# A change to a kernel

A Trainium2 kernel in raw Bass. Each change is traced through the code before it is run; then its result is given, and at the end why.

## The inputs

From the reference program:

~~~python
D_MODEL = 1024
BATCH = 1
SEQ = 512
DEPTH = 2
DEC_BATCH = 8
DEC_SEQ = 4
PAST_LEN = 4096
PAGE_SIZE = 128
N_MIXERS = 2
N_A = (DEPTH + 1) // 2
N_B = DEPTH // 2
H_A = 8
DV_A = D_MODEL // H_A
DK_A = DV_A // 2
CHUNK_A = 64
IN_A = 2 * H_A * DK_A + 2 * D_MODEL + 2 * H_A
CONV_W = 3
D_FF = 4 * D_MODEL
N_MOD = 6
EPS = 1e-6
kernel_name = "mlstm_shortconv_hybrid_step"
_drawn_inputs = setup_inputs
def setup_inputs(seed: int = 0) -> dict:
    key = jax.random.key(seed)
    ks = jax.random.split(key, 24)
    def nrm(k, shape, s):
        return jax.random.normal(k, shape, jnp.float32) * s
    d = D_MODEL
    return {
        "x_prompt": nrm(ks[0], (BATCH, SEQ, d), 1.0),
        "x_sample": nrm(ks[1], (DEC_BATCH, DEC_SEQ, d), 1.0),
        "c_prompt": nrm(ks[2], (BATCH, d), 1.0),
        "c_sample": nrm(ks[3], (DEC_BATCH, d), 1.0),
        "state_mlstm_C": nrm(ks[4], (N_A, DEC_BATCH, H_A, DK_A, DV_A), DK_A ** -0.5),
        "state_mlstm_n": nrm(ks[5], (N_A, DEC_BATCH, H_A, DK_A), DK_A ** -0.5),
        "state_mlstm_m": nrm(ks[6], (N_A, DEC_BATCH, H_A), 1.0),
        "state_conv": nrm(ks[7], (N_B, DEC_BATCH, CONV_W - 1, d), 1.0),
        "ada_w": nrm(ks[8], (DEPTH, d, N_MOD * d), d ** -0.5),
        "ada_b": nrm(ks[9], (DEPTH, N_MOD * d), 0.02),
        "norm_g": 1.0 + nrm(ks[10], (DEPTH, 2, d), 0.02),
        "final_norm_g": 1.0 + nrm(ks[11], (d,), 0.02),
        "mlstm_w_in": nrm(ks[12], (N_A, d, IN_A), d ** -0.5),
        "mlstm_b_gates": jnp.concatenate([nrm(ks[13], (N_A, H_A), 0.1),
                                          3.0 + nrm(ks[14], (N_A, H_A), 0.1)], axis=-1),
        "mlstm_head_g": 1.0 + nrm(ks[15], (N_A, d), 0.02),
        "mlstm_w_out": nrm(ks[16], (N_A, d, d), d ** -0.5),
        "conv_w_in": nrm(ks[17], (N_B, d, 3 * d), d ** -0.5),
        "conv_w": nrm(ks[18], (N_B, CONV_W, d), CONV_W ** -0.5),
        "conv_w_out": nrm(ks[19], (N_B, d, d), d ** -0.5),
        "mlp_w_up": nrm(ks[20], (DEPTH, d, D_FF), d ** -0.5),
        "mlp_w_down": nrm(ks[21], (DEPTH, D_FF, d), D_FF ** -0.5),
    }
def setup_inputs(seed=0):
    import zlib
    import numpy as np
    out = dict(_drawn_inputs(seed))
    spreads = {}
    factors = {'final_norm_g': 2.752, 'mlstm_head_g': 6.181}
    for name, (base, spread) in spreads.items():
        noise = np.random.default_rng([zlib.crc32(name.encode()), seed]).standard_normal(out[name].shape)
        drawn = base * np.exp(spread * noise) if base else spread * noise
        out[name] = __import__('jax').numpy.asarray(drawn.astype(out[name].dtype))
    for name, factor in factors.items():
        out[name] = (out[name] * factor).astype(out[name].dtype)
    return out
~~~

## The kernel

This version passes the check below. Parts that the changes do not touch are left out, as marked.

~~~python
import concourse.bass as bass
from concourse import mybir
from contextlib import ExitStack
F32 = mybir.dt.float32
F32R = mybir.dt.float32r
ALU = mybir.AluOpType
ACT = mybir.ActivationFunctionType
AX = mybir.AxisListType
P = 128
D = 1024
KT = D // P
SEQ, SB, ST = 512, 8, 4
PH, SH = SEQ // 2, SB * ST // 2
HALF = PH + SH
TOK = 2 * HALF
NS = SB * ST
NSEQ = 1 + SB
H, DK, DV = 8, 64, 128
DVA = DV + 1
NJ = SEQ // P
# ... lines 21 to 26 left out
SLOTS, RAWS, ADAS, LEAD = 4, 2, 2, 3
NMOD = 6
# ... lines 29 to 35 left out
LAST_COL = HALF + PH - 1
T_QK, T_V, T_O, T_WOUT, T_MLP0, T_MLP0L, T_MLP0_LAST = 0, 8, 16, 24, 32, 48, 80
T_CG, T_XT, T_BG, T_COUT, T_MLP1, T_MLP1_LAST, T_END = 96, 104, 112, 120, 128, 176, 192
G_QK, G_V, G_O, G_WOUT, G_MLP0, G_MLP0L, G_MLP0_LAST = 0, 8, 16, 24, 32, 48, 80
G_CG, G_XT, G_BG, G_COUT, G_MLP1, G_MLP1_LAST = 96, 104, 112, 120, 128, 176
# ... lines 41 to 48 stand in the diff
X_NORM0, X_Y, X_NORM1, X_NORM2, X_NORM3 = 0, 8, 16, 24, 32
FAST = (T_MLP0L, T_MLP0L + 16, T_MLP0_LAST, T_MLP1 + 16, T_MLP1 + 32, T_MLP1_LAST)
FAST0 = 3
T_RAW4 = T_MLP0L
SQUARE_AT = {3: (0,), 4: (1, 2), 5: (3,), 6: (4,), 7: (5, 6)}
# ... lines 54 to 75 left out
        self.engine, self.sem, self.n = engine, sem, 0
    def link(self, ins):
        ins.then_inc(self.sem, 1)
        self.n += 1
        self.engine.wait_ge(self.sem, self.n)
def halves(ap):
    return ap.rearrange("p (h c) -> p h c", h=2)
def prompt(ap):
    return halves(ap)[:, :, 0:PH]
def sample(ap):
    return halves(ap)[:, :, PH:HALF]
# ... lines 87 to 90 left out
def build_program(nc, ins, outs):
    ctx = ExitStack()
    with ctx:
        base = (nc.sbuf_base + 63) // 64 * 64
        mark = {"at": base}
        def sb(name, shape, dt=F32, at=None):
            n = 4
            for s in shape[1:]:
                n *= s
            n = (n + 31) // 32 * 32
            if at is None:
                at = mark["at"]
                mark["at"] += n
            return nc.alloc_sbuf_tensor_at(name, shape, dt, offset=at)
# ... lines 105 to 110 left out
        ROW = TOK * 4
        at_x = region(KT * ROW)
        xT = sb("xT", [P, KT, TOK], at=at_x)
# ... lines 114 to 120 left out
        num_s = sb("num_s", [P, H // 4, DVA], at=at_s + 4096)
        qe = sb("qe", [P, H // 2, NS], at=at_s + 4096 + NUMB)
        Cfin = sb("Cfin", [P, H // 2, DVA], at=at_s + 4608 + NUMB)
        assert 4608 + 2 * SEQ * 4 + 3 * NUMB + 4 * (H // 2) * DVA <= KT * ROW
# ... lines 125 to 131 stand in the diff
        Hh = sb("Hh", [P, KT, TOK], F32R, at=at_h)
# ... lines 133 to 138 stand in the diff
        qs = sb("qs", [P, H // 2, NS], at=at_t)
        ks = sb("ks", [P, H // 2, NS], at=at_t + 512)
        tok = sb("tok", [P, 3, NJ, H], at=at_t + 1024)
        yrow = sb("yrow", [P, NJ, D], at=at_X)
        yrow_s = sb("yrow_s", [NS, D], at=at_X + NJ * D * 4)
        raw = sb("raw", [P, RAWS, KT, P])
        aring = sb("aring", [P, ADAS, 2, QW])
# ... lines 146 to 149 left out
        early0 = sb("early0", [P, 8, 2, QW], at=at_w)
        modT = sb("modT", [P, 2 * NMOD, KT, NSEQ])
        gain = sb("gain", [P, KT, NSEQ])
        par0 = sb("par0", [P, P])
# ... lines 154 to 156 left out
        cpad = sb("cpad", [P, KT, GW])
        at_row = region(D * 4)
        adaT = sb("adaT", [P, KT, GW], at=at_row)
# ... lines 160 to 179 left out
        samp = sb("samp", [P, KT, NS], at=at_n)
        acc = sb("acc", [P, TOK], at=at_n + ROW)
        xr = sb("xr", [P, TOK], at=at_n + 2 * ROW)
        hb = [sb(f"hb{i}", [P, TOK], at=at_n + (3 + i) * ROW) for i in range(2)]
# ... lines 184 to 195 left out
        at_f = region(2 * 4 * ROW + KT * ROW + NJ * H * DK * 4)
        qT = sb("qT", [P, H // 2, SEQ], at=at_f)
        kT = sb("kT", [P, H // 2, SEQ], at=at_f + 8192)
        Yh = sb("Yh", [P, KT, TOK], F32R, at=at_f)
# ... lines 200 to 205 stand in the diff
        rows = [rows_all[:, i, :] for i in range(6)]
        erow = sb("erow", [H, SEQ - P], at=at_f + 14 * ROW)
        gw = 8 * 40 * 4
        graw = sb("graw", [P, KT, 40], at=at_f + 14 * ROW)
        gh = sb("gh", [P, KT, 40], F32R, at=at_f + 14 * ROW + gw)
        gl = sb("gl", [P, KT, 40], F32R, at=at_f + 14 * ROW + 2 * gw)
# ... lines 212 to 226 left out
        XN = (None, (Yh, Yl), (Xh, Xl), (Xh, Xl))
# ... lines 228 to 243 left out
        B = ctx.enter_context(nc.psum_tensor("B", [P, 4, 512], F32))
        B4, B5, B7, B6 = [B[:, i, :] for i in range(4)]
        rstd = B[:, 1:3, 0:HALF]
        SUMS = 500
        ada_out = B4[:, 0:KT * GW]
        def ada_tile(a):
            if a >= QUADS * KT and a % 4 == 3:
                return free_l[:, 0:4, HALF:HALF + QW // 2].rearrange("p (r h) c -> p r h c", h=2)
            if a >= QUADS * KT:
                return aring2[:, a % 4]
            if a >= RING * KT:
# ... lines 255 to 261 stand in the diff
        edec = nc.dram_tensor("edec", [H, SEQ - P], F32, kind="Internal").ap()
        negm = nc.dram_tensor("negm", [H, SEQ], F32, kind="Internal").ap()
        s_raw = [sem(f"raw_in{i}") for i in range(RAWS)]
        s_early = [sem(f"early_in{i}") for i in range(ADA_RING)]
        s_ada = [sem(f"ada_in{i}") for i in range(ADAS)]
        s_ada2 = [sem(f"ada_late_in{i}") for i in range(4)]
        s_bat = sem("ada_batch_in")
        s_au = sem("ada_tile_used")
# ... lines 270 to 275 left out
        s_tr = sem("ada_turned")
        s_mod = sem("mod_ready")
        s_kx = sem("x_operand")
        s_hh = sem("norm_h")
        s_hhi = sem("norm_hi")
# ... lines 281 to 284 left out
        s_root = sem("rms_spread")
        s_sm, s_smh = sem("norm_sample"), sem("norm_sample_hi")
        s_acc = sem("squares_summed")
        s_v, s_a, s_p = sem("vector_chain"), sem("scalar_chain"), sem("gpsimd_chain")
        s_xin = [sem(f"x_in{i}") for i in range(NJ + 1)]
        s_xsq, s_hx = sem("x_squared"), sem("norm_0_full")
# ... lines 291 to 294 left out
        s_xt, s_xe, s_xst, s_xse = sem("x_turned"), sem("x_stored"), sem("xs_turned"), sem("xs_stored")
# ... lines 296 to 329 left out
        s_gn, s_xph, s_xp, s_xps, s_sc = sem("gain_ready"), sem("raw_x_high"), sem("raw_x"), sem("raw_x_samples"), sem("first_tiles_scaled")
# ... lines 331 to 370 left out
        def ada_fetch(queue, a):
            n, quad, k = ADA_ORDER[a // KT], a // 4 % 2, 2 * (a % 4)
            src = ins["ada_w"][n // NMOD].rearrange("(k p) n -> p k n", p=P)
            c = n % NMOD * D + QW * quad
            if a >= QUADS * KT and a % 4 == 3:
                for r in range(2):
                    queue.dma_start(ada_tile(a)[:, r], src[:, k + r, c:c + QW].rearrange("p (h c) -> p h c", h=2))\
                        .then_inc(s_ada2[3], 16)
                return
            queue.dma_start(ada_tile(a), src[:, k:k + 2, c:c + QW])\
                .then_inc(s_ada2[a % 4] if a >= QUADS * KT else s_ada2[a % ADAS] if a >= RING * KT else s_bat if a >= BATCH * KT else s_ada[a % ADAS] if a >= ADA_RING else s_early[a], 16)
        @block.sync
        def _(sp):
# ... lines 384 to 395 left out
            nc.sync.dma_start(crow[0:1, :], ins["c_prompt"]).then_inc(s_cin, 16)
            nc.sync.dma_start(crow[1:NSEQ, :], ins["c_sample"]).then_inc(s_cin, 16)
            for a in range(2):
                ada_fetch(nc.sync, a)
# ... lines 400 to 408 stand in the diff
            unit(T_V, w_in, D, order=range(3))
            nc.sync.dma_start(nrow[0:SB * H // 2, :], ins["state_mlstm_n"][0].rearrange("b (a h) d -> (b a) (h d)", h=2)).then_inc(s_nin, 16)
            def state_rows(c, a):
                return c.rearrange("b (a h) d e -> a (h d) b e", h=2)[a]
            sp.wait_ge(s_kx, X_NORM0 + KT)
# ... lines 414 to 424 left out
            for part in range(2):
                for k in range(4 * part, 4 * part + 4):
                    nc.sync.dma_start(xT[:, k, :], xspill[:, k * TOK:(k + 1) * TOK]).then_inc(s_back[part], 16)
# ... lines 428 to 470 left out
        def _(act):
            chain = Count(act, s_a)
            def hi(t, j=None, per=0):
                if t >= T_END:
                    return
                if fast_of(t) is not None:
                    hi_group(fast_of(t)[1], 0, t - fast_of(t)[1])
                    return
                raw_wait(act, t)
                if t >= SLOTS and fast_of(t - SLOTS) is not None:
                    v, u = fast_of(t - SLOTS)
                    act.wait_ge(s_pu, NP * (PAIRS * v + 3) + min(2 * (t - u - KT) + 2, NP))
                elif t >= SLOTS:
                    act.wait_ge(s_used, at(t - SLOTS + 1, j, per))
                else:
                    act.wait_ge(s_au, 8)
                nc.scalar.activation(wh[:, t % SLOTS], raw_of(t), ACT.Copy).then_inc(s_hi, 1)
# ... lines 488 to 562 left out
            def to_own(func):
                def evac(t, g, j, per_t, per_g):
# ... lines 565 to 571 left out
                    nc.scalar.activation(halves(dst[:, :]), slot(g), func).then_inc(s_ev, 1)
                return evac
            def to_v(t, g, j, per_t, per_g):
# ... lines 575 to 577 left out
                nc.scalar.activation(halves(stage[g % 2][:, :]), slot(g), ACT.Copy).then_inc(s_ev, 1)
            def to_qk(t, g, j, per_t, per_g):
# ... lines 580 to 582 left out
                nc.scalar.activation(dst_s[:, m % 4, :].rearrange("p (h c) -> p h c", h=2), slot(g)[:, :, PH:HALF], ACT.Copy).then_inc(s_dr, 1)
                nc.scalar.activation(dst[:, m % 4, :].rearrange("p (h c) -> p h c", h=2), slot(g)[:, :, 0:PH], ACT.Copy).then_inc(s_ev, 1)
            def to_u(t, g, j, per_t, per_g):
# ... lines 586 to 590 left out
                nc.scalar.activation(
                    u[:, m, 2 + SEQ:UROW].rearrange("p (h b t) -> p h b t", h=2, t=2 + ST)[:, :, :, 2:2 + ST],
                    ps[:, :, PH:HALF].rearrange("p h (b t) -> p h b t", t=ST), ACT.Copy).then_inc(s_ev, 1)
            def ada_next(k):
                act.wait_ge(s_au, 2 * (k + 1))
                for a in range(2 * (k + 1), min(2 * (k + 2), BATCH * KT)):
                    ada_fetch(nc.scalar, a)
            def ring_next(k):
                if k == 4 * RING - 1:
                    act.wait_ge(s_cud, 1)
                act.wait_ge(s_au, 2 * (k + 1))
                for a in range(2 * (k + 1), 2 * (k + 2)):
                    ada_fetch(nc.scalar, a)
            def quad_next(n, q):
                act.wait_ge(s_au, KT * n + 4 * q)
                for a in range(KT * n + 4 * q, KT * n + 4 * q + 4):
                    ada_fetch(nc.scalar, a)
            def batch_next(n, i):
                act.wait_ge(s_used, done(T_MLP0 + FIRST))
# ... lines 610 to 616 stand in the diff
            def first_unit(n, t0, g0, layer, which, finish, evac, after={}, ada=None, squares=None):
                raw_hi(n, KT - 1)
                hi(t0 + LEAD)
                norm_hi(n, layer, which, (0,))
                finish(n, 0, g0)
# ... lines 622 to 641 left out
            def first_square(v, g0, m):
                act.wait_ge(s_ev, done(g0 + m + 1))
# ... lines 644 to 651 left out
            def first_relu(n, o, g):
# ... lines 653 to 655 left out
                nc.scalar.activation(sample(s), sample(s), ACT.Relu).then_inc(s_ev, 1)
            def first_u(n, o, g):
# ... lines 658 to 660 left out
                nc.scalar.activation(u[:, o, 2 + SEQ:UROW].rearrange("p (h b t) -> p h b t", h=2, t=2 + ST)[:, :, :, 2:2 + ST],
                                     sample4(s), ACT.Copy).then_inc(s_ev, 1)
# ... lines 663 to 675 left out
            def mixed(t0, g0, n, evac, j=None, per_t=0, per_g=0, per_n=0, after={}, ada_after=ADA_AFTER, raws=None):
                for m in range(KT):
                    t = t0 + m
                    if t != T_QK and m != 1:
                        hi(t + LEAD, j, per_t)
                    if m == 0:
                        hi(t + 1 + LEAD, j, per_t)
                    if evac is not None:
                        evac(t, g0 + m, j, per_t, per_g)
                    if m in after:
                        after[m]()
                    if raws is not None and m:
# ... lines 688 to 713 stand in the diff
                    if k == 0:
                        samples()
            pin = [(parrow0[0:96, :], ins["ada_b"].rearrange("l (a p) -> (l a) p", p=P)),
                   (parrow0[96:128, :], ins["norm_g"].rearrange("l w (a p) -> (l w a) p", p=P)),
# ... lines 718 to 723 left out
            nc.scalar.activation(cexp[:, :, :], B5[:, 0:KT * NSEQ].rearrange("p (k c) -> p k c", k=KT), ACT.Exp,
                                 scale=-1.0).then_inc(s_silu, 1)
# ... lines 726 to 732 left out
                last.then_inc(s_xsq, 1)
            for k in range(KT):
                act.wait_ge(s_xt, k + 1)
                nc.scalar.activation(prompt(xT[:, k, :]), G[:, k % 4, :].rearrange("p (h c) -> p h c", h=2),
# ... lines 737 to 744 stand in the diff
            chain.link(nc.scalar.activation(rows[1][:, :], rows[0][:, :], ACT.Exp, scale=-1.0))
            nc.scalar.activation(rows[2][:, :], rows[1][:, :], ACT.Ln, bias=1.0).then_inc(s_ra, 1)
            def rows_prompt():
                act.wait_ge(s_rv, 2)
# ... lines 749 to 757 left out
            def rows_sample():
                act.wait_ge(s_rv, 3)
                nc.scalar.activation(sample(rows[1][:, :]), sample(rows[1][:, :]), ACT.Exp)
                nc.scalar.activation(sample(rows[2][:, :]), sample(rows[2][:, :]), ACT.Exp).then_inc(s_ra, 1)
            def query_decays(a):
# ... lines 763 to 766 left out
                else:
                    act.wait_ge(s_em, 16)
                    act.wait_ge(s_kx, X_NORM0 + KT)
                for h2 in range(2):
                    h = 2 * a + h2
                    nc.scalar.dma_start(qdec[a % 2][DK * h2:DK * (h2 + 1), :], edec[h:h + 1, :].broadcast_to((DK, SEQ - P))).then_inc(s_qin[a % 2], 16)
            def maxima_out():
# ... lines 774 to 777 left out
                for hf in range(2):
                    nc.scalar.dma_start(outs[8][0, 4 * hf:4 * hf + 4].rearrange("b h -> h b"),
                                        sample4(rows[0][:, :])[:, hf, :, ST - 1]).then_inc(s_bo, 16)
            def rows_out():
                nc.scalar.dma_start(negm.rearrange("h (a c) -> h a c", a=2), prompt(rows[4][:, :])).then_inc(s_nm, 16)
# ... lines 783 to 902 left out
            for j in range(2):
                scale = rms[:, 1, j:j + 1]
# ... lines 905 to 907 left out
        def _(pool):
# ... lines 909 to 935 left out
            gates = ins["mlstm_w_in"][0].rearrange("(k p) n -> p k n", p=P)[:, :, 3 * D:3 * D + 2 * H]
# ... lines 937 to 1018 left out
        def _(dve):
# ... lines 1020 to 1048 left out
            def residual(gate, stats_before=None):
                def drain(m, g, j, per):
# ... lines 1051 to 1061 left out
                    V.tensor_tensor(sample(xT[:, m, :]), sample(xT[:, m, :]),
                                    small_s[:, :].rearrange("p (h c) -> p h c", h=2), ALU.add).then_inc(s_dr, 1)
# ... lines 1064 to 1067 left out
            def squares(m, n):
                if m == 0:
                    dve.wait_ge(s_kx, (X_NORM0, X_NORM1, X_NORM2, X_NORM3)[n - 1] + KT)
# ... lines 1071 to 1078 left out
            def unit(g0, drain, j=None, per=0):
                for m in range(KT):
                    drain(m, g0 + m, j, per)
            def combine(n):
                dve.wait_ge(s_au, KT * (n + 1))
                if n:
                    dve.wait_ge(s_mod, n)
                V.transpose(adaT[:, :, :].rearrange("p m s -> p (m s)"), ada_out).then_inc(s_tr, 1)
                dve.wait_ge(s_tr, n + 1)
                d = ADA_ORDER[n]
                V.tensor_tensor(modT[:, d, :, :], adaT[:, :, 0:NSEQ],
                                par0[:, d * KT:(d + 1) * KT].unsqueeze(2).broadcast_to((P, KT, NSEQ)), ALU.add).then_inc(s_mod, 1)
            def norm_diag(n):
                dve.wait_ge(s_sum, n)
                V.tensor_scalar(rms[:, 0, :], B6[:, SUMS:SUMS + NJ + 1], 1.0 / D, EPS, ALU.mult, ALU.add).then_inc(s_stat, 1)
                spread_diag(n)
            def spread_diag(n):
                dve.wait_ge(s_rms, n + 1)
                V.tensor_tensor(diag[:, :, :], ident[:, :].unsqueeze(1).broadcast_to((P, NJ + 1, P)),
                                rms[:, 1, :].unsqueeze(2).broadcast_to((P, NJ + 1, P)), ALU.mult).then_inc(s_diag, 1)
            seq_cols = lambda t: t[:, :, 1:NSEQ].unsqueeze(3).broadcast_to((P, KT, SB, ST))
            samples_of = lambda t: t[:, :, :].rearrange("p k (h c) -> p k h c", h=2)[:, :, :, PH:HALF]
            X_OF = (X_NORM0, X_NORM1, X_NORM2, X_NORM3)
# ... lines 1102 to 1123 stand in the diff
                sh = layer * NMOD + 3 * which
                dve.wait_ge(s_mod, (0, 5, 12, 12)[n])
                hi_, lo_ = [t[:, :, :].rearrange("p k (h c) -> p k h c", h=2) for t in XP[n]]
                c1 = HALF + SB // 2
                for cols, src in ((slice(HALF, c1), modT[:, sh, :, 1:NSEQ].rearrange("p k (h b) -> p k h b", h=2)),
# ... lines 1129 to 1131 left out
            def raw_samples(n, k0, k1):
# ... lines 1133 to 1136 left out
                V.tensor_tensor(lo_, packed[:, k0:k1], hi_.bitcast(F32), ALU.subtract).then_inc(s_xps, 1)
# ... lines 1138 to 1151 left out
            def scale_first(n, o, t0, g0):
                g = g0 + o
                dve.wait_ge(s_used, done(t0 + o + 1))
# ... lines 1155 to 1158 left out
                V.tensor_tensor(sample4(s), sample4(s),
                                ps[:, :, HALF:HALF + SB // 2].unsqueeze(3).broadcast_to((P, 2, SB // 2, ST)), ALU.add).then_inc(s_sc, 1)
            def norm_apply(n, layer, which, t0, g0):
                sh = layer * NMOD + 3 * which
                xh, xl = XN[n]
                norm_diag(n)
                dve.wait_ge(s_root, n + 1)
                chain.link(V.tensor_copy(halves(xr[:, :]), rstd))
                def scaled(k):
                    if k >= 2:
                        dve.wait_ge(s_kx, X_OF[n] + k - 1)
                    V.scalar_tensor_tensor(prompt(hb[k % 2][:, :]), prompt(xT[:, k, :]), gain[:, k, 0:1],
                                           prompt(xr[:, :]), ALU.mult, ALU.mult).then_inc(s_hh, 1)
                scaled(0)
                chain.link(V.tensor_tensor(packed, packed, sample(xr[:, :]).unsqueeze(1).broadcast_to((P, KT, 2, SH)), ALU.mult))
                V.tensor_tensor(by_seq, by_seq, seq_cols(modT[:, sh]), ALU.add).then_inc(s_sm, 1)
# ... lines 1175 to 1181 stand in the diff
                    dve.wait_ge(s_hhi, KT * n + k + 1)
                    V.scalar_tensor_tensor(prompt(xl[:, k, :]), prompt(hb[k % 2][:, :]), modT[:, sh, k, 0:1],
                                           prompt(xh[:, k, :].bitcast(F32)), ALU.add, ALU.subtract).then_inc(s_kx, 1)
                    if k == 0:
# ... lines 1186 to 1188 left out
            def weight_sums(u, p):
# ... lines 1190 to 1198 left out
                V.tensor_tensor(wsum[:, 0, :], r2[:, 0, :], r2[:, 1, :], ALU.add).then_inc(s_v, 1)
                chain.n += 1
                chain.link(V.tensor_tensor(wsum[:, 3, :], r1[:, 0, :], r2[:, 0, :], ALU.add))
                V.tensor_tensor(wsum[:, 1, :], wsum[:, 0, :], r1[:, 0, :], ALU.add).then_inc(s_ws, 1)
                dve.wait_ge(s_ws, 2 * n + 1)
                V.tensor_tensor(wsum[:, 2, :], wsum[:, 1, :], r1[:, 1, :], ALU.add).then_inc(s_ws, 1)
            def lo_group(u, p, i):
# ... lines 1206 to 1208 left out
                V.tensor_tensor(wl8[:, b0:b1, :], src, wh8[:, b0:b1, :].bitcast(F32), ALU.subtract).then_inc(s_wlo, 1)
            def add_part(u, p, c, i, j):
# ... lines 1211 to 1215 left out
                V.tensor_tensor(comb[p % 2][:, c, :], G[:, BANKS[p][i], 0:HALF], part[FAST.index(u) // FAST0][:, j, :], ALU.add).then_inc(s_cadd, 1)
            def h_low(u, p):
# ... lines 1218 to 1220 left out
                V.tensor_tensor(lo_, comb[p % 2][:, :, :].rearrange("p (a h) c -> p a (h c)", h=2), hi_.bitcast(F32), ALU.subtract).then_inc(s_hfl, 1)
# ... lines 1222 to 1245 left out
            def x_sums(n, i, xh, xl):
# ... lines 1247 to 1260 left out
                V.scalar_tensor_tensor(tsum[:, 3, :], tsum[:, 1, :], -1.0, b21, ALU.mult, ALU.subtract).then_inc(s_tf, 1)
            def x_sums_low(n, i):
                dve.wait_ge(s_thi, PAIRS * n + i + 1)
                V.tensor_tensor(Tl[n][:, i], tsum[:, :, :], Th[n][:, i].bitcast(F32), ALU.subtract).then_inc(s_tlo, 1)
# ... lines 1265 to 1271 left out
            V.tensor_copy(par0[:, :], B7[:, 0:P])
            V.tensor_copy(par1[:, :], B7[:, P:P + 40]).then_inc(s_ptd, 1)
            dve.wait_ge(s_ptd, 1)
            dve.wait_ge(s_xsq, NJ + 1)
            V.tensor_scalar(rms[:, 0, :], rms[:, 1, :], 1.0 / D, EPS, ALU.mult, ALU.add).then_inc(s_stat, 1)
# ... lines 1277 to 1308 stand in the diff
            lf = sqb[0:H, :]
            for hf, bank in enumerate((B5, B7)):
                cols = slice(hf * HALF, (hf + 1) * HALF)
                V.tensor_scalar(R[3][:, cols], bank[0:H, 0:HALF], bgate[0:H, :], None, ALU.add)
                V.tensor_scalar(R[4][:, cols], bank[32:32 + H, 0:HALF], bgate[32:32 + H, :], None, ALU.add)
# ... lines 1314 to 1337 left out
            V.tensor_tensor(S4[2], S4[4], spread(m0), ALU.add).then_inc(s_rv, 1)
            dve.wait_ge(s_kx, X_NORM0 + KT)
            V.memset(vtok[:, :, :, DV:DVA], 1.0)
            dve.wait_ge(s_ra, 3)
            V.tensor_copy(srows[:, :, :].rearrange("p r (h c) -> p r h c", h=2),
                          rows_all[:, 1:6, :].rearrange("p r (h c) -> p r h c", h=2)[:, :, :, PH:HALF]).then_inc(s_pk, 1)
# ... lines 1344 to 1612 left out
            for j, bank in ((2, B4), (3, B5)):
                scale = rms[:, 1, j:j + 1]
# ... lines 1615 to 1620 left out
        def _(pe):
            mm = nc.tensor.matmul
# ... lines 1623 to 1646 left out
            def pair_steps(t, g, xh, xl, width, order, free, ready, between=None):
                for k, o in order:
                    if k == 0:
                        split_wait(pe, t + o, None, 0)
                        free(o)
                    if o == 0:
                        ready(k)
                    s, q = (t + o) % SLOTS, 2 * ((g + o) % 2)
                    first, final = k == 0, k == KT - 1
                    for w, x, st, en in ((wh, xh, first, False), (wh, xl, False, False), (wl, xh, False, final)):
                        for hf in range(2):
                            last = mm(G[:, q + hf, 0:width], w[:, s, k, :], x[:, k, hf * width:(hf + 1) * width],
                                      start=st, stop=en)
                    if final:
                        last.then_inc(s_used, 1)
                    if between is not None:
                        between(k, o)
            def slots_drained(g):
                def free(o):
                    if g + o >= 2:
                        pe.wait_ge(s_ev, done(g + o - 1))
                return free
            def tile_pair(t, g, xh, xl, j, per_t, per_g, ready):
                pair_steps(t, g, xh, xl, HALF, IN_STEP, slots_drained(g), ready)
# ... lines 1671 to 1754 left out
            def fast_down(u, t, g, xh, xl):
                v = FAST.index(u)
                for pos, o in lagging(4):
# ... lines 1758 to 1768 left out
                    for w, x, st, en in ((wh, xh, pos == 0, False), (wh, xl, False, False), (wl, xh, False, pos == KT - 1)):
                        for hf in range(2):
                            last = mm(G[:, q + hf, 0:HALF], w[:, s, k, :], x[:, k, hf * HALF:(hf + 1) * HALF], start=st, stop=en)
                    if pos == KT - 1:
# ... lines 1773 to 1780 stand in the diff
                    elif a >= QUADS * KT:
                        uses = 2 * (n - QUADS) + a // 4 % 2 + (KT // ADAS if a % 4 < ADAS else 0)
                        pe.wait_ge(s_ada2[a % 4], (32 if a % 4 == 3 else 16) * (uses + 1))
                    elif a >= RING * KT:
                        pe.wait_ge(s_ada2[a % ADAS], 16 * ((a - RING * KT) // ADAS + 1))
                    elif a >= BATCH * KT:
                        pe.wait_ge(s_bat, 16 * KT)
                    else:
                        pe.wait_ge(s_ada[a % ADAS], 16 * ((a - ADA_RING) // ADAS + 1))
                    for r in range(2):
                        kk = 2 * (a % 4) + r
                        for g in range(GROUPS):
                            if a >= QUADS * KT and a % 4 == 3:
# ... lines 1794 to 1800 stand in the diff
                for k in range(4 * n, 4 * n + 4):
                    ada_pair(k)
            def unit(t0, g0, xh, xl, j=None, per_t=0, per_g=0, ready=None):
# ... lines 1804 to 1814 stand in the diff
                            post(m)
                    if m in ada_after:
                        ada_pair(4 * n + ada_after[m])
            def stats(n):
                pe.wait_ge(s_acc, n)
                pe.wait_ge(s_mod, (1, 5, 12, 12, 12)[n])
# ... lines 1821 to 1823 left out
            def spread(n):
# ... lines 1825 to 1829 left out
                last.then_inc(s_root, 1)
            def x_ready(x0):
                return lambda k: pe.wait_ge(s_kx, x0 + k + 1)
            def drained(g0, j=None, per=0):
                return lambda k: pe.wait_ge(s_dr, at(g0 + k + 1, j, per))
# ... lines 1835 to 1849 left out
            for k in range(KT):
                if k >= 4:
                    pe.wait_ge(s_xe, k - 3)
                if k == 5:
                    pe.wait_ge(s_ptd, 1)
                    pe.wait_ge(s_diag, 1)
                    for jt in range(NJ):
                        mm((B5, B7)[jt // 2][:, jt % 2 * P:(jt % 2 + 1) * P], ones[:, :], diag[:, jt, :], start=True, stop=True)
                    for hf, bank in enumerate((B5, B7)):
                        last = mm(bank[:, PH:HALF], ones[:, :], diag[:, NJ, hf * SH:(hf + 1) * SH], start=True, stop=True)
                    last.then_inc(s_root, 1)
# ... lines 1861 to 1867 stand in the diff
            def gates(k):
                pe.wait_ge(s_kx, X_NORM0 + k + 1)
                for w, x, st, en in ((gh, Xh, k == 0, False), (gh, Xl, False, False), (gl, Xh, False, k == KT - 1)):
                    for hf, bank in enumerate((B5, B7)):
# ... lines 1872 to 1879 stand in the diff
                    pe.wait_ge(s_rv, 3)
                    for i, r in enumerate((3, 1, 5)):
                        for jt in range(NJ):
# ... lines 1883 to 1889 stand in the diff
                for jt in range(NJ):
                    last = turn((B7, B4)[n % 2][:, jt * P:(jt + 1) * P], kT[:, n, jt * P:(jt + 1) * P], P)
                return last
            def before_heads(k):
                if k == 1:
                    pe.wait_ge(s_ttd, 1)
                    pe.wait_ge(s_ev, done(G_QK + KT))
                    pe.wait_ge(s_mod, 3)
# ... lines 1898 to 1933 left out
            def head(h):
                a, pr = h // 2, slice(DK * (h % 2), DK * (h % 2) + DK)
                def between(k):
# ... lines 1937 to 2005 left out
            def gate_steps(m):
                def between(k):
# ... lines 2008 to 2022 left out
            def state_products(m):
                def between(k):
# ... lines 2025 to 2044 left out
            def turn_n(m):
                def between(k):
# ... lines 2047 to 2139 left out
~~~

## The check

Each version is built for the chip and then run in the instruction-level simulator with its race detector on. The run must end, and the outputs must be finite and agree with the reference within bounds. A version can fail by a data race, a semaphore race, a deadlock, NaN or inf, wrong values, a read of memory that it has not written, or a refusal by the build. The simulator fills memory that was never written with NaN and refuses most reads of bytes that still belong to an earlier tile.

## Change 1, to the kernel above

~~~diff
--- before.py
+++ after.py
@@ -41,8 +41,9 @@
 ADA_AFTER = {1: 0, 3: 1, 5: 2, 6: 3}
 ADA_AFTER_O = {2: 0, 4: 1, 5: 2, 6: 3}
 ADA_AFTER_W = {2: 0, 3: 1, 4: 2, 5: 3}
-ADA_ORDER = (0, 1, 2, 4, 3, *range(5, 2 * NMOD))
+ADA_ORDER = (1, 0, 2, 4, 3, *range(5, 2 * NMOD))
 ADA_RING = 16
+EARLY = (0, 1, 2, 3, 8, 9, 10, 11, 4, 5, 6, 7, 12, 13, 14, 15)
 BATCH = 5
 GROUPS, GW, QW = 4, 32, 512
 ADA_END = 2 * NMOD * KT
@@ -125,7 +126,7 @@
         at_X = mark["at"]
         Xh = sb("Xh", [P, KT, TOK], F32R)
         Xl = sb("Xl", [P, KT, TOK], F32R)
-        early1 = sb("early1", [P, 8, 2, QW], at=at_X)
+        early_x = [sb(f"early_x{i}", [P, 2, 2, QW], at=at_X + (8 * i + 4) * ROW) for i in range(2)]
         batch = sb("batch", [P, KT, 2, QW], at=at_X)
         assert 8 * D * 4 <= 2 * KT * ROW
         at_h = region(2 * KT * ROW)
@@ -133,6 +134,7 @@
         Hl = sb("Hl", [P, KT, TOK], F32R, at=at_h + KT * ROW)
         xin = sb("xin", [P, NJ + 1, D], at=at_h)
         xn = sb("xn", [P, KT, TOK], at=at_h)
+        early_h = sb("early_h", [P, 3, 2, QW], at=at_h + (NJ + 1) * D * 4)
         vtok = sb("vtok", [P, NJ, H, DVA], at=at_h)
         C0 = sb("C0", [P, SB, H // 2, DVA], at=at_h + NJ * H * DVA * 4)
         at_t = at_h + (NJ + SB // 2) * H * DVA * 4
@@ -200,6 +202,7 @@
         hsT = sb("hsT", [P, KT, TOK], at=at_f + 8 * ROW)
         Yl = sb("Yl", [P, KT, TOK], F32R, at=at_f + 8 * ROW)
         ktok = sb("ktok", [P, NJ, H * DK], at=at_f + 16 * ROW)
+        early_f = sb("early_f", [P, 2, QW], at=at_f + 16 * ROW)
         kam = [sb(f"kam{i}", [NS, SB, P], at=at_f + 16 * ROW + i * SB * P * 4) for i in range(2)]
         vtok_s = sb("vtok_s", [NS, H, DVA])
         rows_all = sb("rows_all", [H, 6, TOK], at=at_f + 8 * ROW)
@@ -255,7 +258,13 @@
                 return aring2[:, a % ADAS]
             if a >= BATCH * KT:
                 return batch[:, a % KT]
-            return aring[:, a % ADAS] if a >= ADA_RING else (early0 if a < 8 else early1)[:, a % 8]
+            if a >= ADA_RING:
+                return aring[:, a % ADAS]
+            if a % KT < 4:
+                return early0[:, a // KT * 4 + a % 4]
+            if a < KT:
+                return early_x[a // 2 % 2][:, a % 2]
+            return early_h[:, a - 12] if a < ADA_RING - 1 else early_f[:, :, :]
         def slot(g):
             return G[:, 2 * (g % 2):2 * (g % 2) + 2, 0:HALF]
         xspill = nc.dram_tensor("xspill", [P, KT * TOK], F32, kind="Internal").ap()
@@ -400,9 +409,11 @@
             for j in range(NJ):
                 nc.sync.dma_start(xin[:, j, :], ins["x_prompt"][0, j * P:(j + 1) * P, :]).then_inc(s_xin[j], 16)
             nc.sync.dma_start(xin[0:NS, NJ, :], ins["x_sample"].rearrange("b t n -> (b t) n")).then_inc(s_xin[NJ], 16)
-            for a in range(2, ADA_RING):
+            for a in EARLY[2:8]:
                 ada_fetch(nc.sync, a)
             unit(T_QK, w_in, 0, order=range(RAWS))
+            for a in EARLY[8:]:
+                ada_fetch(nc.sync, a)
             for a in range(ADA_RING, ADA_RING + ADAS):
                 ada_fetch(nc.sync, a)
             unit(T_QK, w_in, 0, order=range(RAWS, KT))
@@ -610,7 +621,7 @@
                 for a in range(KT * n + 2 * i, KT * n + 2 * i + 2):
                     ada_fetch(nc.scalar, a)
             def raw_hi(n, k):
-                act.wait_ge(s_gn, n + 1)
+                act.wait_ge(s_gn, n)
                 act.wait_ge(s_dr, done((0, G_WOUT, G_MLP0_LAST + 8, G_COUT)[n] + k + 1))
                 nc.scalar.activation(prompt(XP[n][0][:, k, :]), prompt(xT[:, k, :]), ACT.Identity, scale=gain[:, k, 0:1])\
                     .then_inc(s_xph, 1)
@@ -688,26 +699,29 @@
                         raw_hi(raws, m - 1)
                     if m in ada_after:
                         ada_next(4 * n + ada_after[m])
+            def first_norm_hi(q):
+                ks = slice(4 * q, 4 * q + 4)
+                act.wait_ge(s_sm, q + 1)
+                for k in range(4 * q, 4 * q + 4):
+                    full = dict(bias=modT[:, 0, k, 0:1], scale=gain[:, k, 0:1])
+                    nc.scalar.activation(prompt(Xh[:, k, :]), prompt(xn[:, k, :]), ACT.Identity, **full).then_inc(s_hhi, 1)
+                    if k % 4 == 0:
+                        nc.scalar.activation(Xh[:, ks, :].rearrange("p k (h c) -> p k h c", h=2)[:, :, :, PH:HALF],
+                                             samp[:, ks, :].rearrange("p k (h c) -> p k h c", h=2), ACT.Copy).then_inc(s_smh, 1)
+                    if k % 2:
+                        if k >= 2:
+                            act.wait_ge(s_kx, X_NORM0 + k - 1)
+                        nc.scalar.activation(prompt(hb[1][:, :]), prompt(xn[:, k, :]), ACT.Identity, **full).then_inc(s_hx, 1)
+                        if q == 0:
+                            hi(k // 2)
             def norm_hi(n, layer, which, ks=range(KT)):
-                xh = Xh if n == 0 else XN[n][0]
+                xh = XN[n][0]
                 def samples():
-                    act.wait_ge(s_sm, n + 1)
+                    act.wait_ge(s_sm, n + 2)
                     nc.scalar.activation(xh[:, :, :].rearrange("p k (h c) -> p k h c", h=2)[:, :, :, PH:HALF],
                                          samp[:, :, :].rearrange("p k (h c) -> p k h c", h=2), ACT.Copy).then_inc(s_smh, 1)
                 sh = layer * NMOD + 3 * which
-                if n == 0:
-                    samples()
                 for k in ks:
-                    if n == 0:
-                        if k in (2, 4, 6):
-                            hi(k // 2 - 1)
-                        full = dict(bias=modT[:, sh, k, 0:1], scale=gain[:, k, 0:1])
-                        nc.scalar.activation(prompt(Xh[:, k, :]), prompt(xn[:, k, :]), ACT.Identity, **full).then_inc(s_hhi, 1)
-                        if k % 2:
-                            if k >= 2:
-                                act.wait_ge(s_kx, X_NORM0 + k - 1)
-                            nc.scalar.activation(prompt(hb[1][:, :]), prompt(xn[:, k, :]), ACT.Identity, **full).then_inc(s_hx, 1)
-                        continue
                     act.wait_ge(s_hh, KT * (n - 1) + k + 1)
                     nc.scalar.activation(prompt(xh[:, k, :]), prompt(hb[k % 2][:, :]), ACT.Identity,
                                          bias=modT[:, sh, k, 0:1]).then_inc(s_hhi, 1)
@@ -737,8 +751,9 @@
                                      ACT.Copy).then_inc(s_xe, 1)
             act.wait_ge(s_gin, 80)
             nc.scalar.activation(gh[:, :, :], graw[:, :, :], ACT.Copy).then_inc(s_gs, 1)
-            act.wait_ge(s_au, ADA_RING)
-            norm_hi(0, 0, 0)
+            first_norm_hi(0)
+            first_norm_hi(1)
+            hi(2)
             hi(3)
             nc.scalar.dma_start(xspill, xT[:, :, :].rearrange("p k c -> p (k c)")).then_inc(s_spill, 16)
             act.wait_ge(s_rv, 1)
@@ -1102,22 +1117,56 @@
             def norm_gain(n, layer, which):
                 sc = layer * NMOD + 3 * which + 1
                 dve.wait_ge(s_mod, (2, 4, 12, 12)[n])
-                if n >= 1:
-                    dve.wait_ge(s_kx, X_OF[n - 1] + KT)
+                dve.wait_ge(s_kx, X_OF[n - 1] + KT)
                 chain.link(V.tensor_scalar(gain[:, :, :], modT[:, sc, :, :], 1.0, None, ALU.add))
                 gcol = 96 + (layer * 2 + which) * KT
                 V.tensor_tensor(gain[:, :, :], gain[:, :, :],
                                 par0[:, gcol:gcol + KT].unsqueeze(2).broadcast_to((P, KT, NSEQ)), ALU.mult).then_inc(s_gn, 1)
-                dve.wait_ge(s_gn, n + 1)
-            def norm_samples(n, layer, which):
-                sh = layer * NMOD + 3 * which
-                by_seq = samp[:, :, :].rearrange("p k (b t) -> p k b t", t=ST)
-                chain.link(V.tensor_tensor(by_seq, by_seq, seq_cols(gain), ALU.mult))
-                V.tensor_tensor(by_seq, by_seq, seq_cols(modT[:, sh]), ALU.add).then_inc(s_sm, 1)
-            def norm_samples_lo(n):
-                dve.wait_ge(s_smh, n + 1)
-                V.tensor_tensor(samples_of(Xl), samp[:, :, :].rearrange("p k (h c) -> p k h c", h=2),
-                                samples_of(Xh).bitcast(F32), ALU.subtract)
+                dve.wait_ge(s_gn, n)
+            def first_mod(n, q):
+                d, ks = ADA_ORDER[n], slice(4 * q, 4 * q + 4)
+                dve.wait_ge(s_au, 8 * q + 4 * n + 4)
+                turned = V.transpose(adaT[:, 4 * n:4 * n + 4, :].rearrange("p m s -> p (m s)"),
+                                     B4[:, 2 * P * n + P * q:2 * P * n + P * (q + 1)])
+                if q:
+                    turned.then_inc(s_tr, 1)
+                    dve.wait_ge(s_tr, n + 1)
+                else:
+                    chain.link(turned)
+                added = V.tensor_tensor(modT[:, d, ks, :], adaT[:, 4 * n:4 * n + 4, 0:NSEQ],
+                                        par0[:, d * KT + 4 * q:d * KT + 4 * q + 4].unsqueeze(2).broadcast_to((P, 4, NSEQ)), ALU.add)
+                if q:
+                    added.then_inc(s_mod, 1)
+                    dve.wait_ge(s_mod, n + 1)
+                else:
+                    chain.link(added)
+            def first_norm(q):
+                ks, gcol = slice(4 * q, 4 * q + 4), 96 + 4 * q
+                half = samp[:, ks, :].rearrange("p k (b t) -> p k b t", t=ST)
+                first_mod(0, q)
+                chain.link(V.tensor_scalar(gain[:, ks, :], modT[:, 1, ks, :], 1.0, None, ALU.add))
+                chain.link(V.tensor_tensor(gain[:, ks, :], gain[:, ks, :],
+                                           par0[:, gcol:gcol + 4].unsqueeze(2).broadcast_to((P, 4, NSEQ)), ALU.mult))
+                chain.link(V.tensor_tensor(half, half, seq_cols(gain)[:, ks], ALU.mult))
+                first_mod(1, q)
+                V.tensor_tensor(half, half, seq_cols(modT[:, 0])[:, ks], ALU.add).then_inc(s_sm, 1)
+            def first_norm_low(q):
+                ks = slice(4 * q, 4 * q + 4)
+                for k in range(4 * q, 4 * q + 4):
+                    if k % 2 == 0:
+                        if k >= 2:
+                            dve.wait_ge(s_kx, X_NORM0 + k - 1)
+                        chain.link(V.tensor_scalar(prompt(hb[0][:, :]), prompt(xn[:, k, :]), gain[:, k, 0:1],
+                                                   modT[:, 0, k, 0:1], ALU.mult, ALU.add))
+                    if k % 4 == 0:
+                        dve.wait_ge(s_smh, q + 1)
+                        V.tensor_tensor(samples_of(Xl)[:, ks], samp[:, ks, :].rearrange("p k (h c) -> p k h c", h=2),
+                                        samples_of(Xh)[:, ks].bitcast(F32), ALU.subtract)
+                    if k % 2:
+                        dve.wait_ge(s_hx, k // 2 + 1)
+                    dve.wait_ge(s_hhi, k + 1)
+                    V.tensor_tensor(prompt(Xl[:, k, :]), prompt(hb[k % 2][:, :]), prompt(Xh[:, k, :].bitcast(F32)),
+                                    ALU.subtract).then_inc(s_kx, 1)
             packed = samp[:, :, :].rearrange("p k (h c) -> p k h c", h=2)
             by_seq = samp[:, :, :].rearrange("p k (b t) -> p k b t", t=ST)
             def raw_shifts(n, layer, which):
@@ -1175,7 +1224,7 @@
                 scale_first(n, 0, t0, g0)
                 for k in range(KT):
                     if k == 0:
-                        dve.wait_ge(s_smh, n + 1)
+                        dve.wait_ge(s_smh, n + 2)
                         V.tensor_tensor(samples_of(xl), packed, samples_of(xh).bitcast(F32), ALU.subtract)
                     elif k + 1 < KT:
                         scaled(k + 1)
@@ -1277,32 +1326,25 @@
             dve.wait_ge(s_xst, 1)
             V.tensor_copy(samples_of(xT), B6[:, 0:KT * NS].rearrange("p (k h c) -> p k h c", k=KT, h=2)).then_inc(s_xse, 1)
             spread_diag(0)
+            dve.wait_ge(s_root, 1)
+            dve.wait_ge(s_xse, 1)
+            chain.link(V.tensor_copy(halves(xr[:, :]), rstd))
+            def scaled_x(ks):
+                for k in ks:
+                    dve.wait_ge(s_xe, k + 1)
+                    last = V.tensor_tensor(prompt(xn[:, k, :]), prompt(xT[:, k, :]), prompt(xr[:, :]), ALU.mult)
+                chain.link(last)
+            dve.wait_ge(s_xt, KT)
+            chain.link(V.tensor_tensor(samp[:, :, :].rearrange("p k (h c) -> p k h c", h=2), samples_of(xT),
+                                       sample(xr[:, :]).unsqueeze(1).broadcast_to((P, KT, 2, SH)), ALU.mult))
+            scaled_x(range(4))
             dve.wait_ge(s_gs, 1)
             V.tensor_tensor(gl[:, :, :], graw[:, :, :], gh[:, :, :].bitcast(F32), ALU.subtract).then_inc(s_gs, 1)
-            dve.wait_ge(s_root, 1)
-            dve.wait_ge(s_xt, KT)
-            dve.wait_ge(s_xse, 1)
-            for k in range(KT):
-                dve.wait_ge(s_xe, k + 1)
-                V.tensor_tensor(prompt(xn[:, k, :]), prompt(xT[:, k, :]), rstd[:, :, 0:PH], ALU.mult)
-            chain.link(V.tensor_tensor(samp[:, :, :].rearrange("p k (h c) -> p k h c", h=2), samples_of(xT),
-                                       rstd[:, :, PH:HALF].unsqueeze(1).broadcast_to((P, KT, 2, SH)), ALU.mult))
-            combine(0)
-            combine(1)
-            norm_gain(0, 0, 0)
-            norm_samples(0, 0, 0)
-            norm_samples_lo(0)
-            for k in range(KT):
-                if k % 2:
-                    dve.wait_ge(s_hx, k // 2 + 1)
-                else:
-                    if k >= 2:
-                        dve.wait_ge(s_kx, X_NORM0 + k - 1)
-                    chain.link(V.tensor_scalar(prompt(hb[0][:, :]), prompt(xn[:, k, :]), gain[:, k, 0:1],
-                                               modT[:, 0, k, 0:1], ALU.mult, ALU.add))
-                dve.wait_ge(s_hhi, k + 1)
-                V.tensor_tensor(prompt(Xl[:, k, :]), prompt(hb[k % 2][:, :]), prompt(Xh[:, k, :].bitcast(F32)),
-                                ALU.subtract).then_inc(s_kx, 1)
+            first_norm(0)
+            first_norm_low(0)
+            scaled_x(range(4, KT))
+            first_norm(1)
+            first_norm_low(1)
             dve.wait_ge(s_gp, 1)
             dve.wait_ge(s_gin, 80)
             R = [r[:, :] for r in rows]
@@ -1773,8 +1815,9 @@
                         last.then_inc(s_used, 1)
             def ada_pair(k):
                 n, quad = k // 4, k // 2 % 2
-                if k % 4 == 0 and n:
+                if k % 4 == 0 and n >= 2:
                     pe.wait_ge(s_tr, n)
+                out = B4[:, 2 * P:4 * P] if n == 1 else ada_out
                 for a in (2 * k, 2 * k + 1):
                     if a < ADA_RING:
                         pe.wait_ge(s_early[a], 16)
@@ -1794,7 +1837,7 @@
                                 columns = ada_tile(a)[:, r].rearrange("p h (t g c) -> p g h t c", t=2, g=GROUPS)[:, g]
                             else:
                                 columns = ada_tile(a)[:, r, :].rearrange("p (t g c) -> p g t c", t=GROUPS, g=GROUPS)[:, g]
-                            last = mm(ada_out[GW * g:GW * (g + 1), P * quad:P * (quad + 1)], cpad[:, kk, :], columns,
+                            last = mm(out[GW * g:GW * (g + 1), P * quad:P * (quad + 1)], cpad[:, kk, :], columns,
                                       start=(kk == 0), stop=(kk == KT - 1), tile_position=(0, GW * g))
                     last.then_inc(s_au, 1)
             def ada_batch(n):
@@ -1804,11 +1847,11 @@
                 tile_pair(t0, g0, xh, xl, j, per_t, per_g, ready)
                 for m in range(2, KT):
                     tile(t0 + m, g0 + m, xh, xl, j, per_t, per_g)
-            def mixed(t0, g0, n, xh, xl, ready, j=None, per_t=0, per_g=0, per_n=0, post=None, between=None, ada_after=ADA_AFTER):
+            def mixed(t0, g0, n, xh, xl, ready, j=None, per_t=0, per_g=0, per_n=0, post=None, between=None, ada_after=ADA_AFTER, pair=tile_pair):
                 for m in range(KT):
                     t = t0 + m
                     if m == 0 and ready is not None:
-                        tile_pair(t, g0, xh, xl, j, per_t, per_g, ready)
+                        pair(t, g0, xh, xl, j, per_t, per_g, ready)
                     if m > 1 or ready is None:
                         tile(t, g0 + m, xh, xl, j, per_t, per_g, None if between is None else between(m))
                         if post is not None:
@@ -1861,7 +1904,7 @@
                 for jt in range(NJ):
                     last = turn(G[:, k % 4, jt * P:(jt + 1) * P], xin[:, jt, k * P:(k + 1) * P], P)
                 last.then_inc(s_xt, 1)
-            for k in range(1, 8):
+            for k in (1, 4, 5):
                 ada_pair(k)
             pe.wait_ge(s_gs, 2)
             pe.wait_ge(s_xe, KT)
@@ -1872,8 +1915,19 @@
                         last = mm(bank[0:40, 0:HALF], w[:, k, :], x[:, k, hf * HALF:(hf + 1) * HALF], start=st, stop=en)
                 if k == KT - 1:
                     last.then_inc(s_gp, 1)
-            gates(0)
-            gates(1)
+            for k in range(4):
+                gates(k)
+            ada_pair(2)
+            ada_pair(3)
+            def head_pair(t, g, xh, xl, j, per_t, per_g, ready):
+                def steps(k, o):
+                    if (k, o) == (3, 0):
+                        ada_pair(6)
+                        ada_pair(7)
+                    if k >= 4 and o == 1:
+                        gates(k)
+                order = (*((k, o) for o in range(2) for k in range(4)), *((k, o) for k in range(4, KT) for o in range(2)))
+                pair_steps(t, g, xh, xl, HALF, order, slots_drained(g), ready, steps)
             def post_k(m):
                 if m == KT - 1:
                     pe.wait_ge(s_ra, 3)
@@ -1883,7 +1937,7 @@
                             c = (i * NJ + jt) * H
                             last = turn(B7[:, c:c + H], rows[r][:, col(jt * P):col(jt * P) + P], H)
                     last.then_inc(s_tt, 1)
-            mixed(T_QK, G_QK, 2, Xh, Xl, None, post=post_k, between=lambda m: (lambda k: gates(k + 2) if m == 0 and k + 2 < KT else None))
+            mixed(T_QK, G_QK, 2, Xh, Xl, x_ready(X_NORM0), post=post_k, pair=head_pair)
             def turn_keys(n):
                 if n >= 2:
                     pe.wait_ge(s_ktd, n - 1)
~~~

### Trace

1. The hunks, in order.
 - `ADA_ORDER` begins 1, 0; `EARLY` is a fetch order.
 - `early1` is replaced by `early_x` (Xh/Xl rows 4..7), `early_h` (after xin) and `early_f` (at_f+16·ROW). `ada_tile` is remapped to match.
 - sync queue: `EARLY[2:8]`, then raw tiles 0 and 1, then `EARLY[8:]`.
 - ACT: `raw_hi` waits s_gn ≥ n. `first_norm_hi(q)` replaces the n=0 branch of `norm_hi`, and `samples` waits s_sm n+2.
 - DVE: `first_mod`, `first_norm` and `first_norm_low` replace combine(0), combine(1) and the norm_samples helpers. s_gn and s_smh targets move, and rstd is copied to `xr`.
 - PE: the s_tr wait applies only for n ≥ 2, and n=1 writes B4[:, 256:512]. Pairs run 1,4,5, then 2,3, then 6,7 inside `head_pair`, with the gates interleaved.

2. Bytes of the early tiles. TOK = 544, so ROW = 2176.
 - `early_x0` lies at 8704..16896 past at_X, inside Xh rows 4..7 (8704..17408).
 - `early_x1` lies at 26112..34304, inside Xl rows 4..7 (up to 34816).
 - `early_h` lies at 20480..32768 past at_h. xin ends at 20480, xn at 17408, and at_t is 33024.
 - `early_f` takes 4096 bytes from at_f+34816. rows_all ends at 14·ROW and gl ends at 14·ROW+3840 = 34304, so they are clear of it.
 - Indices: a=4,5 use early_x[0], a=6,7 use early_x[1], a=12..14 use early_h[0..2], a=15 uses early_f. a=0..3 and 8..11 use early0[0..3] and early0[4..7]. All are distinct.
 - Buffers placed in the omitted lines cannot be compared.

3. Could the norm overwrite early tiles still being read? Half 0 writes only Xh and Xl rows 0..3, the sample columns included, through `ks`. Half 1 waits s_sm ≥ 2, which follows `dve.wait_ge(s_au, 16)`, so every early tile has been consumed. C0 covers 16512..33024 of at_h and overlaps early_h. The printed `sp.wait_ge(s_kx, X_NORM0 + KT)` stands before the omitted state loads, and s_kx = 8 lies behind s_au = 16. For early0, `hi(0)` waits s_au ≥ 8. The first eight increments are a=0..3 (pairs 0,1) and 8..11 (pairs 4,5), exactly early0's contents. This closes.

4. s_au counts. Pairs 0,1 give 4; 4,5 give 8; 2,3 give 12; 6,7 give 16. The wait `8 * q + 4 * n + 4` gives 4 (n0,q0), 8 (n1,q0), 12 (n0,q1) and 16 (n1,q1), which match. Columns `2*P*n + P*q` are 0, 256, 128 and 384, matching `out` and `P * quad`. DVE transposes 32×32 blocks, so four blocks fall into adaT[4n..4n+3], the right values for modT[ks].

5. Zero regions in B4. `start=(kk == 0)` clears the bits of the whole bank in the quadrant. Each group is complete before the next starts: pairs (0,1), (4,5), (2,3), (6,7). Only bits are cleared, so finished columns keep their data. Accumulation is right.

6. Who orders the DVE reads of B4 against PE?
 - The old `if k % 4 == 0 and n: pe.wait_ge(s_tr, n)` held pair 4 until combine(0)'s transpose had read the bank. The new condition is `n >= 2`.
 - After pair 1, s_au = 4. DVE may run `V.transpose(adaT..., B4[:, 0:128])`, reading all 128 partitions of bank B4. PE goes straight on to `ada_pair(4)` and `ada_pair(5)`. Their only waits are s_early[8..11], incremented by DMAs, and they write B4[:, 256:384] in all four quadrants, g = 0..3.
 - Does any other semaphore order the two? `s_gs` ≥ 2 and `s_xe` are waited after pair 5. The gates' s_kx waits are later too. DVE's own wait is 4, not 8. Nothing orders the transpose with pairs 4 and 5.
 - Columns are disjoint, but the Trainium skill's PSUM page says two engines on one bank × 32-partition quadrant collide even at disjoint columns, TensorE write against VectorE read included. It says to guard by bank × quadrant.

7. The second half has the same shape. After pair 3, s_au = 12 and DVE reads B4[:, 128:256]. PE runs k=0..3 of tile 0, whose ready waits reach only s_kx ≥ 4, already met. At `(k, o) == (3, 0)` it writes B4[:, 384:512] by pairs 6 and 7. No wait covers the n=0, q=1 transpose. Pair 2 against the q=0 reads is ordered: `gates(3)` needs s_kx ≥ 4, after both q=0 transposes. Pair 8 waits s_tr ≥ 2, after both q=1 transposes.

8. Deadlock.
 - ACT q=0 goes s_sm 1, s_hhi 1, s_smh 1, s_hhi 2, s_hx 1, hi(0); at k=3 it waits s_kx ≥ 2, from DVE's k=1. DVE k=3 waits s_hx 2 and s_hhi 4.
 - PE gets s_kx 4, runs pairs 2 and 3, then tile 0 on hi(0), then pairs 6 and 7, before tile 1 is waited for.
 - s_au 16 releases s_sm 2 and ACT's second half; hi(2) and hi(3) follow. The head pair needs only tiles 0 and 1. In half 1, k=4 waits s_kx ≥ 3 and k=5 waits s_kx ≥ 4, both met. No cycle.

9. Buffers hb. DVE's hb[0] at k=2 waits s_kx ≥ 1, and at k=6 waits s_kx ≥ 5. ACT's hb[1] at k=7 waits s_kx ≥ 6. Each is past the last reader. xn is written after `dve.wait_ge(s_xt, KT)`, so xin under it is done with. rstd goes to xr before gates(0) overwrites B5 and B7, since gates(0) needs s_kx 1.

10. Moved counts. s_sm and s_smh reach 2 in the first norm, so n=1 waits 3 on both sides. s_tr and s_mod each reach 2. s_gn now reaches n at norm n; `raw_hi` and norm_gain both wait n, while users in omitted lines are not visible. gates(0..3) precede head_pair and 4..7 come at o == 1, so all eight are accumulated in order.

11. Weighing. Addresses, counts and values close. What remains is step 6: a PE write and a DVE read of bank B4 in the same quadrants with no order, repeated in step 7. Whether the accesses meet in time depends on DMA arrival, but the missing order holds on every schedule. The forecast is a PSUM bank conflict, reported as a data race. The doubt is whether the detector looks at the bank or only at the disjoint bytes.

Verdict before the run: it fails with a data race (chance of passing: 42 in 100).

### Result

The version failed with a data race.

~~~text
PsumBankConflict: PSUM bank conflict (core 0): DVE READ(B) and the earlier PE WRITE(B) both use PSUM bank 4, partitions 0-31, and nothing orders them: the earlier instruction is PE instruction #117 and engine DVE is only synchronized with PE instructions through #88.
Prior Instruction I-5859 :  PE Matmult out=[dt.float32@B_set+256:[[2048, 32], [1, 128]]] in=[dt.float32@early0_82_set+7680:[[8192, 128], [128, 4], [1, 32]], dt.float32@cpad_89_set+224:[[256, 128], [1, 32]]] start_tensor_calc=False stop_tensor_calc=True tile_size=(128, 32) tile_position=(0, 0) 
Current Instruction I-2960 : DVE StreamTranspose wait:S[ada_tile_used]>=4 out=[dt.float32@adaT_90_set:[[256, 128], [1, 128]]] in=[dt.float32@B_set:[[2048, 128], [1, 128]]]  update:S[vector_chain]++1
~~~

## Trying a fix

Steps 6 and 7 found this fault. PE #117 is the first-quadrant kk = 7 matmul of pair 5, on slot 7 of `early0`. It writes B4 from column 256. DVE I-2960 reads B4[:, 0:128] after s_au >= 4, which reaches only PE #88, the end of pair 1.

~~~diff
--- before.py
+++ after.py
@@ -1126,5 +1126,5 @@
             def first_mod(n, q):
                 d, ks = ADA_ORDER[n], slice(4 * q, 4 * q + 4)
-                dve.wait_ge(s_au, 8 * q + 4 * n + 4)
+                dve.wait_ge(s_au, 8 * (q + 1))
                 turned = V.transpose(adaT[:, 4 * n:4 * n + 4, :].rearrange("p m s -> p (m s)"),
                                      B4[:, 2 * P * n + P * q:2 * P * n + P * (q + 1)])
~~~

Both reads of half 0 now follow pair 5, and both of half 1 follow pair 7. Pair 2 still waits behind `gates(3)`, hence behind the half 0 reads, and pair 8 behind s_tr >= 2. No cycle arises: pairs 6 and 7 need only s_kx = 4 and tile 0, neither of which rests on a half 1 transpose. The remaining risk is a second fault in left-out lines, such as another user of `xr` or of the early tiles' bytes. Chance of passing: 80 in 100.

The patched version passed the check.

The pass confirms `8 * (q + 1)` for both halves together; the patched version was not run on a chip. It cures the fault by order. What it gives up is the n = 0 transpose and gain work of a half beside that half's n = 1 pairs. "pairs 6 and 7 need only s_kx = 4 and tile 0" is false: they also wait `pe.wait_ge(s_early[a], 16)`, which only the DMAs meet.

## Why change 1 failed

The deciding rule is the Trainium skill's, on its PSUM page: a TensorE write and a VectorE read of one bank × 32-partition quadrant collide even at disjoint columns. In the passing kernel, `if k % 4 == 0 and n:` held pair 4 on s_tr ≥ 1, behind the transpose of `combine(0)`, which itself waited for s_au 8. On a chip, colliding reads mostly return wrong data when the two overlap in time (not run).

The trace in hindsight. The forecast was right, and step 6 decided it. Steps 3, 4 and 5 hold too: the early tiles' order, the s_au counts 4, 8, 12 and 16, and the finished columns that keep their data. The result settles step 11's doubt: for two engines' accesses to PSUM, the detector judges by bank and partitions, not only by bytes. Step 7's second overlap was not reported, and its "No wait covers" also leans on `split_wait`, which is left out. In the patched version that overlap is gone, because the half 1 reads wait for s_au 16. Steps 2 and 10 left omitted buffers and s_gn users open, and the patched version's pass shows no fault there.

To carry over. When a PSUM result is split so that one engine reads a finished part while PE fills the rest, check order by bank × quadrant rather than by column, and find what replaces each semaphore wait whose condition was narrowed.
